# A change to a kernel

A Trainium2 kernel in raw Bass. Each change is traced through the code before it is run; then its result is given, and at the end why.

## The inputs

From the reference program:

~~~python
D_MODEL = 1024
BATCH = 1
SEQ = 256
DEPTH = 2
N_MEM = 256
HEAD_DIM = 64
ROT_DIM = HEAD_DIM // 4
ROPE_THETA = 500000.0
EPS = 1e-6
NEG_INF = -1e30
N_MIXERS = 3
A_HEADS = D_MODEL // HEAD_DIM
A_WIDTH = A_HEADS * HEAD_DIM
A_PATTERNS = ((128, 1), (512, 4), (2048, 16))
A_BLOCK = 64
B_HEADS = D_MODEL // (2 * HEAD_DIM)
B_WIDTH = B_HEADS * 2 * HEAD_DIM
B_QBLOCK = 128
C_HEADS = D_MODEL // HEAD_DIM
C_KV_HEADS = max(1, C_HEADS // 8)
C_GROUP = C_HEADS // C_KV_HEADS
C_Q_WIDTH = C_HEADS * HEAD_DIM
C_KV_WIDTH = C_KV_HEADS * HEAD_DIM
C_RADIUS = 128
C_BLOCK = 128
X_HEADS = 4
X_HEAD_DIM = D_MODEL // X_HEADS
_FF_RAW = -(-8 * D_MODEL // 3)
D_FF = -(-_FF_RAW // 256) * 256
N_A = len(range(0, DEPTH, N_MIXERS))
N_B = len(range(1, DEPTH, N_MIXERS))
N_C = len(range(2, DEPTH, N_MIXERS))
N_META = 16
DN_HEADS = 4
DN_DK = 128
DN_DV = 128
DN_KEY = DN_HEADS * DN_DK
DN_VAL = DN_HEADS * DN_DV
CONV_W = 4
CHUNK = 64
SA_HEADS = 8
SA_DH = 64
SA_W = SA_HEADS * SA_DH
def setup_inputs(seed=0):
    out = dict(first_inputs(seed))
    for name, value in second_inputs(seed + 1).items():
        if name != "x":
            out[name + "_2"] = value
    return out
def setup_inputs(seed=0):
    import zlib
    import numpy as np
    out = dict(_drawn_inputs(seed))
    spreads = {}
    factors = {'b_lam_q1': 5.668, 'dn_norm_g_2': 6.242, 'b_grp_2': 8.0, 'b_rtr_2': 4.083}
    for name, (base, spread) in spreads.items():
        noise = np.random.default_rng([zlib.crc32(name.encode()), seed]).standard_normal(out[name].shape)
        drawn = base * np.exp(spread * noise) if base else spread * noise
        out[name] = __import__('jax').numpy.asarray(drawn.astype(out[name].dtype))
    for name, factor in factors.items():
        out[name] = (out[name] * factor).astype(out[name].dtype)
    return out
~~~

## The kernel

This version passes the check below. Parts that the changes do not touch are left out, as marked.

~~~python
import math
from contextlib import ExitStack
import numpy as np
import concourse.bass as bass
# ... lines 5 to 10 stand in the diff
P = 128
DM = 1024
KT = DM // P
S1 = 256
META = 16
S2 = S1 + META
DEPTH = 2
DFF = 2816
FT = DFF // P
HD = 64
# ... lines 21 to 26 stand in the diff
             iq=3592, ik=4104, iw=4168)
# ... lines 28 to 40 left out
def offsets(widths):
    at, out = 0, {}
# ... lines 43 to 46 left out
def tables():
    i = np.arange(128)
    one = {k: np.zeros((128, w), np.float32) for k, w in TABLES.items()}
    two = {k: np.zeros((128, w), np.float32) for k, w in TABLES2.items()}
# ... lines 51 to 89 left out
def build(nc, A, out):
    ctx = ExitStack()
    with ctx:
        def sb(name, shape, dt=F32, stack=ctx):
            return stack.enter_context(nc.sbuf_tensor(name, shape, dt))
        def sem(name):
# ... lines 96 to 102 stand in the diff
        eps6 = sb("eps6", [P, 1])
# ... lines 104 to 125 stand in the diff
        invf = tab1[:, O1["invf"][0]:O1["invf"][0] + 1]
        maskA = tab1[:, O1["maskA"][0]:O1["maskA"][0] + 2 * S1]
        hx = hT[:, :, META:S2]
# ... lines 129 to 134 stand in the diff
        rmax = small[:, 0:12].rearrange("p (a c j) -> p a c j", a=3, c=2)
# ... lines 136 to 140 left out
        ps = ctx.enter_context(nc.psum_tensor("ps", [P, BANKS, BANK_W], F32))
# ... lines 142 to 179 left out
        ks = sb("ks", [P, 4, S2], stack=middle)
# ... lines 181 to 230 left out
        yacc = yT
# ... lines 232 to 237 stand in the diff
        rope_ready = sem("rope_ready")
# ... lines 239 to 245 left out
        u_ready = sem("u_ready")
        mem_u = sem("mem_u")
# ... lines 248 to 252 left out
        v_ready = sem("v_ready")
# ... lines 254 to 257 left out
        o_ready = sem("o_ready")
# ... lines 259 to 262 left out
        sub_done = sem("sub_done")
        silu_ready = sem("silu_ready")
        hid_ready = sem("hid_ready")
# ... lines 266 to 324 left out
        loop_full = [sem(f"loop_full{b}") for b in range(BANKS)]
        loop_free = [sem(f"loop_free{b}") for b in range(BANKS)]
# ... lines 327 to 335 left out
        tiles = {}
        turn = [0]
        def take(*key, bank=None):
            if bank is None:
                bank = turn[0] % BANKS
                turn[0] += 1
            use[bank] += 1
            tiles[key] = (bank, use[bank])
        slot_loads = [0] * SLOTS
# ... lines 345 to 355 stand in the diff
            last_tile[slot] = last
# ... lines 357 to 385 left out
        def cols(w, a, b):
            return w[:, a:b].rearrange("(k p) n -> p k n", p=P)
# ... lines 388 to 393 left out
        for l in range(DEPTH):
            kind = "AB"[l]
            w_in = A["a_w_in"][0] if l == 0 else A["b_w_in"][0]
            w_out = A["a_w_out"][0] if l == 0 else A["b_w_out"][0]
            n0 = 1 + 6 * l
# ... lines 399 to 453 stand in the diff
        ROT = [("sq", 4), ("sk", 4), ("iq", 4), ("ik", 1)]
# ... lines 455 to 478 left out
        for l in range(DEPTH):
            w2in = A["w_in_2"][l]
            take("sm", l)
            for nm, at in PROJ:
                for i in range(4):
                    take("c", l, at + i)
                chunk((nm, l), [(0, 8, 512, cols(w2in, SPLIT[nm], SPLIT[nm] + 512))], ("c", l, at + 3),
                      slot=PROJ.index((nm, at)))
# ... lines 487 to 554 left out
        def _(sp):
            sp.dma_start(tab1[:, :], A["tables1"]).then_inc(const_in, 16)
            sp.dma_start(xin, A["x"][0].rearrange("(t p) n -> p t n", p=P)).then_inc(x_in, 16)
            sp.dma_start(memin, A["mem"][0].rearrange("(t p) n -> p t n", p=P)).then_inc(mem_in, 16)
# ... lines 559 to 562 left out
            sp.dma_start(grows[112:113, 0, :], A["b_sub_g"]).then_inc(const_in, 16)
            for l in range(DEPTH):
                sp.dma_start(grows[0:48, 1 + l, :],
                             A["conv_w_2"][l].rearrange("w (t p) -> (w t) p", p=P)).then_inc(const_in, 16)
                sp.dma_start(grows[48:49, 1 + l, :], A["dn_norm_g_2"][l:l + 1]).then_inc(const_in, 16)
                for n, name in enumerate(("ln1_g_2", "ln1_b_2", "ln2_g_2", "ln2_b_2")):
                    sp.dma_start(grows[49 + 8 * n:57 + 8 * n, 1 + l, :],
                                 A[name][l].rearrange("(k p) -> k p", p=P)).then_inc(const_in, 16)
# ... lines 571 to 576 stand in the diff
                    sp.dma_start(small_w[:, :, at:at + n], cols(w, c0, c0 + n)).then_inc(small_in, 16)
                sp.dma_start(router_w[:, :, 0:4], cols(A["w_grp_2"][l], 0, 4)).then_inc(router_in, 16)
# ... lines 579 to 585 stand in the diff
                        for at, name, n in ((0, "b_grp_2", 4), (4, "b_rtr_2", NE), (36, "a_log_2", 4), (40, "dt_bias_2", 4)):
                            sp.dma_start(rows2[:, l, at:at + n], A[name][l:l + 1, :].to_broadcast([P, n])).then_inc(const2_in[0], 16)
                    sp.dma_start(meta_rows, A["meta_tokens_2"]).then_inc(meta_in, 16)
                    narrow_weights(0)
                    continue
                if slot == "experts":
                    l, before = parts, last
                    def expert_loads(g):
                        for s_ in range(SLOTS):
                            if s_ < 4:
                                for at, name in ((0, "w1_2"), (2048, "w3_2")):
                                    src = A[name][l, bass.ds(g * 4 + s_, 1)].rearrange("o (k p) n -> p (o k) n", p=P)
                                    sp.dma_start(ring[:, s_, at:at + 2048].rearrange("p (k n) -> p k n", k=KT), src)\
                                        .then_inc(loaded[s_], 16)
                            else:
                                src = A["w2_2"][l, bass.ds(g * 4 + 2 * (s_ - 4), 2)].rearrange("e (k p) n -> p (e k) n", p=P)
                                sp.dma_start(ring[:, s_, :].rearrange("p (k n) -> p k n", k=4), src).then_inc(loaded[s_], 16)
                            yield s_
                    for s_ in range(4):
                        b, u = tiles[before[s_]]
                        sp.wait_ge(full[b], u)
# ... lines 607 to 617 left out
                    if l == 0:
                        b, u = tiles[("rt", 0)]
                        sp.wait_ge(full[b], u)
                        narrow_weights(1)
                    continue
                if last is not None:
                    b, u = tiles[last]
                    sp.wait_ge(full[b], u)
                for at, k, width, src in parts:
                    sp.dma_start(ring[:, slot, at:at + k * width].rearrange("p (k n) -> p k n", k=k),
                                 src).then_inc(loaded[slot], 16)
            for t in range(2):
                sp.wait_ge(out_sb, 2 * t + 2)
                sp.dma_start(out[0, P * t:P * t + P, :], uT_flat[:, t, :]).then_inc(stored, 16)
            sp.wait_ge(stored, 32)
        @block.tensor
        def _(pe):
            def begin(*key):
                b, u = tiles[key]
                if u > 1:
                    pe.wait_ge(free[b], u - 1)
                return b
            def weights(*key):
# ... lines 641 to 653 stand in the diff
                for k in range(KT):
                    last = nc.tensor.matmul(ps[0:tn, b, :], src[:, k, t0:t0 + tn],
                                            ring[:, slot, k * 512:k * 512 + 512], start=(k == 0), stop=(k == KT - 1))
                last.then_inc(full[b], 1)
            def sum_squares(n, sem_, base, groups, width):
# ... lines 659 to 721 left out
            b = begin("gT")
            nc.tensor.transpose(ps[:, b, 0:113], grows[0:113, 0, :], ident[0:113, 0:113])
            for l in range(DEPTH):
                last = nc.tensor.transpose(ps[:, b, 113 + 81 * l:194 + 81 * l], grows[0:81, 1 + l, :], ident[0:81, 0:81])
# ... lines 726 to 732 stand in the diff
                p0 = 1 + 3 * l
# ... lines 734 to 759 stand in the diff
                if kind == "B":
                    pe.wait_ge(sub_sq, 1)
                    for c in range(4):
                        b = begin("sub", c)
# ... lines 764 to 816 stand in the diff
            b = begin("metaT")
# ... lines 818 to 820 left out
            def project2(key, slot, at, step, dst_n=S2):
# ... lines 822 to 838 left out
            for l in range(DEPTH):
# ... lines 840 to 894 left out
                    each_head(("vt", l, n), lambda b, h: nc.tensor.transpose(
                        ps[0:L, b, h * P:(h + 1) * P], cv_v[:, h, t0:t0 + L], ident))
# ... lines 897 to 1019 left out
                with nc.tensor.Fori(0, 8) as g:
                    first_step = pe.value_load(steps[0:1, l, bass.ds(g, 1)], min_val=0, max_val=1000)
                    end_step = pe.value_load(steps[0:1, l, bass.ds(g + 1, 1)], min_val=1, max_val=1000)
                    with nc.tensor.Fori(first_step, end_step) as s:
# ... lines 1024 to 1058 left out
                        for a in range(2):
                            b = begin_l(LB["down"][a], 1)
                            for f in range(2):
                                for j in range(4):
                                    at = ((j % 2) * 2 + f) * DM + a * 512
# ... lines 1064 to 1077 left out
            for t in range(2):
                for c in range(2):
                    b = begin("outT", t, c)
                    for a in range(4):
                        last = nc.tensor.transpose(ps[:, b, a * P:(a + 1) * P],
                                                   hx[:, 4 * c + a, t * P:(t + 1) * P], ident)
                    last.then_inc(full[b], 1)
        @block.scalar
        def _(act):
            def filled(*key):
# ... lines 1088 to 1093 stand in the diff
                                         ACT.Square).then_inc(sem_, 1)
            def root(key, width, scale, eps, dst):
                b = filled(*key)
                nc.scalar.activation(dst, ps[:, b, 0:width], ACT.Sqrt, bias=eps, scale=scale).then_inc(free[b], 1)
# ... lines 1098 to 1110 stand in the diff
                n = items(kind)
                def exps(m):
                    act.wait_ge(max_ready, base + m + 1)
                    for c in range(score_tiles(kind)):
                        if kind != "A":
                            b = filled("S", l, kind, m, c)
                        for j in range(2):
                            p = probs[:, m % 3, c, j * S1:(j + 1) * S1]
                            src = p if kind == "A" else ps[:, b, j * S1:(j + 1) * S1]
# ... lines 1120 to 1126 left out
                for m in range(n):
                    b = filled("T", l, kind, m)
                    nc.scalar.activation(probsT[:, m % 2, :], ps[:, b, :], ACT.Copy).then_inc(pt_ready, 1)
# ... lines 1130 to 1133 left out
            for c in range(4):
                b = filled("xT", c)
                nc.scalar.activation(hx[:, 2 * c:2 * c + 2, :], ps[:, b, :].rearrange("p (a t) -> p a t", a=2),
                                     ACT.Copy).then_inc(x_ready, 1)
                nc.scalar.drain().then_inc(free[b], 1)
            for c in range(4):
                b = filled("memT", c)
                nc.scalar.activation(memn[:, 2 * c:2 * c + 2, :], ps[:, b, :].rearrange("p (a t) -> p a t", a=2),
                                     ACT.Copy)
                nc.scalar.drain().then_inc(free[b], 1)
            b = filled("gT")
            nc.scalar.activation(gains[:, :], ps[:, b, 0:275], ACT.Copy).then_inc(gain_cols, 1)
# ... lines 1146 to 1151 stand in the diff
            nc.scalar.activation(lam_parts[:, 2:4], lam_parts[:, 0:2], ACT.Exp).then_inc(lam_exp, 1)
            for l in range(DEPTH):
# ... lines 1154 to 1161 left out
                for g in range(8):
                    b = filled("qk", l, g)
# ... lines 1164 to 1174 stand in the diff
                    for a in range(2):
                        ins = nc.scalar.activation(sq[:, 4 * a:4 * a + 4, 0:S1], oT[:, 4 * a:4 * a + 4, 0:S1], ACT.Square)
                    ins.then_inc(sub_sq, 1)
                    for c in range(4):
                        b = filled("sub", c)
                        nc.scalar.activation(yT[:, 2 * c:2 * c + 2, 0:S1], ps[:, b, :].rearrange("p (a t) -> p a t", a=2),
                                             ACT.Sqrt, bias=eps6[:, :], scale=1.0 / P).then_inc(sub_std, 1)
# ... lines 1182 to 1197 stand in the diff
                for g in range(4):
                    b = filled("xq", l, g)
# ... lines 1200 to 1208 stand in the diff
                for c in range(11):
                    b = filled("g", l, c)
# ... lines 1211 to 1218 stand in the diff
            act.wait_ge(zeros2, 1)
            def copy_out(key, dst, src, sem_, **kw):
                b = filled(*key)
                nc.scalar.activation(dst, src(b), ACT.Copy, **kw).then_inc(sem_, 1)
# ... lines 1223 to 1225 left out
            for l in range(DEPTH):
                b = filled("sm", l)
                nc.scalar.activation(tok[:, 0:2, :], ps[:, b, 0:32].rearrange("p (n c) -> p n c", n=2), ACT.Copy)
                nc.scalar.activation(tok[0:16, 2, :], ps[0:16, b, 32:48], ACT.Copy).then_inc(tok_ready, 1)
# ... lines 1230 to 1329 left out
                with nc.scalar.Fori(0, 8) as g:
                    first_step = act.value_load(steps[0:1, l, bass.ds(g, 1)], min_val=0, max_val=1000)
                    end_step = act.value_load(steps[0:1, l, bass.ds(g + 1, 1)], min_val=1, max_val=1000)
                    with nc.scalar.Fori(first_step, end_step) as s:
                        def copy_l(b, nth, dst, src, sem_):
                            act.wait_ge(loop_full[b], s * L_USES[b] + nth)
                            nc.scalar.activation(dst, src, ACT.Copy).then_inc(sem_, 1)
# ... lines 1337 to 1351 left out
            for t in range(2):
                for c in range(2):
                    b = filled("outT", t, c)
# ... lines 1355 to 1360 stand in the diff
                for lv in range(7):
# ... lines 1362 to 1375 left out
        def _(dve):
            def settle():
                nc.vector.drain()
            def filled(*key):
                b, u = tiles[key]
                dve.wait_ge(full[b], u)
# ... lines 1382 to 1395 stand in the diff
                nc.vector.reciprocal(rstd[:, 0:S1], std[:, 0:S1])
                settle()
                for k in range(KT):
                    nc.vector.scalar_tensor_tensor(out=yT[:, k, 0:S1], in0=yT[:, k, 0:S1], scalar=gains[:, col + k:col + k + 1],
                                                   in1=rstd[:, 0:S1], op0=ALU.mult, op1=ALU.mult)
                settle()
                nc.vector.tensor_tensor(hx[:, :, :], hx[:, :, :], yT[:, :, 0:S1], ALU.add).then_inc(h_ready, 1)
            def attention(l, kind):
# ... lines 1404 to 1406 left out
                def maxima(m):
                    s = m % 3
                    settle()
                    for c in range(score_tiles(kind)):
                        b = filled("S", l, kind, m, c)
                        src = ps[:, b, :]
                        if kind == "A":
                            nc.vector.tensor_tensor(probs[:, s, 0, :], src, maskA, ALU.add).then_inc(free[b], 1)
                            settle()
                            src = probs[:, s, 0, :]
# ... lines 1417 to 1420 left out
                def normalise(m):
# ... lines 1422 to 1429 left out
                    for j in range(2):
                        p = probs[:, s, 0, j * S1:(j + 1) * S1]
                        ins = nc.vector.tensor_scalar(p, p, rden[:, s, 0, j:j + 1], None, ALU.mult)
                    if kind == "B":
                        settle()
                        for j in range(2):
                            p = probs[:, s, 0, j * S1:(j + 1) * S1]
                            p1 = probs[:, s, 1, j * S1:(j + 1) * S1]
                            ins = nc.vector.scalar_tensor_tensor(out=p, in0=p1, scalar=rden[:, s, 1, j:j + 1], in1=p,
                                                                 op0=ALU.mult, op1=ALU.add)
                    ins.then_inc(p_ready, 1)
                def heads_out(m):
                    if kind == "A":
                        if m % 2 == 0:
# ... lines 1444 to 1457 stand in the diff
# ... lines 1458 to 1490 left out
            for a in range(2):
                ins = nc.vector.reduce_sum(lam_parts[:, a:a + 1], lamv[:, 2 * a, :], AX.X)
# ... lines 1493 to 1505 left out
            for l in range(DEPTH):
# ... lines 1507 to 1509 left out
                for g in range(8):
                    b = filled("rot", l, g)
                    qk = (qT if g < 4 else kT)[:, 2 * (g % 4):2 * (g % 4) + 2, :]
# ... lines 1513 to 1517 left out
                    nc.vector.tensor_tensor(qk, qk, tmp, ALU.add).then_inc(qk_ready, 1)
                    settle()
                attention(l, kind)
                if kind == "B":
                    dve.wait_ge(sub_std, 4)
# ... lines 1523 to 1537 stand in the diff
                pre_norm(n0 + 4, 80 + 8 * l)
                for c in range(11):
# ... lines 1540 to 1548 stand in the diff
            def per_head(x, L, w):
# ... lines 1550 to 1567 left out
            for l in range(DEPTH):
# ... lines 1569 to 1580 left out
                for i in range(12):
# ... lines 1582 to 1584 left out
                    for w in range(1, 4):
                        settle()
                        c = G0 + 12 * w + i
                        ins = nc.vector.scalar_tensor_tensor(out=x, in0=conv_in[:, i, w:w + S2], scalar=gains[:, c:c + 1], in1=x,
# ... lines 1589 to 1899 left out
~~~

## The check

Each version is built for the chip and then run in the instruction-level simulator with its race detector on. The run must end, and the outputs must be finite and agree with the reference within bounds. A version can fail by a data race, a semaphore race, a deadlock, NaN or inf, wrong values, a read of memory that it has not written, or a refusal by the build. The simulator fills memory that was never written with NaN and refuses most reads of bytes that still belong to an earlier tile.

## Change 1, to the kernel above

~~~diff
--- before.py
+++ after.py
@@ -5,6 +5,7 @@
 from concourse import mybir
 F32 = mybir.dt.float32
 I32 = mybir.dt.int32
+F32R = mybir.dt.float32r
 ALU = mybir.AluOpType
 ACT = mybir.ActivationFunctionType
 AX = mybir.AxisListType
@@ -21,6 +22,7 @@
 SLOTS = 6
 SLOT_W = 4096
 BANKS = 8
+RAW, HIGH = 6, 4
 BANK_W = 512
 NEG = -1e30
 SPLIT = dict(dq=0, dk=512, dv=1024, dz=1536, db=2048, da=2052, sq=2056, sk=2568, sv=3080,
@@ -96,7 +98,13 @@
             return ctx.enter_context(nc.semaphore(name))
         O1, W1 = offsets(TABLES)
         O2, W2 = offsets(TABLES2)
-        ring = sb("weight_ring", [P, SLOTS, SLOT_W])
+        twins = {}
+        def two_views(name, shape, stack=ctx):
+            with ExitStack() as once:
+                x = sb(name, shape, stack=once)
+            twins[name] = sb(name + "_12", shape, F32R, stack=stack)
+            return x
+        ring = two_views("weight_ring", [P, SLOTS, SLOT_W])
         hT = sb("hT", [P, KT, S2])
         tab1 = sb("tables1", [P, W1])
         ones = sb("ones", [P, P])
@@ -104,22 +112,27 @@
         gains = sb("gains", [P, 113 + 2 * 81])
         std = sb("std", [P, S2])
         rstd = sb("rstd", [P, S2])
-        uT = sb("uT", [P, KT, S2])
+        uT = two_views("uT", [P, KT, S2])
         yT = sb("yT", [P, KT, S2])
         sq = sb("sq", [P, KT, S2])
-        oT = sb("oT", [P, KT, S2])
+        oT = two_views("oT", [P, KT, S2])
         first = ExitStack()
         memn = sb("memn", [P, KT, S1], stack=first)
-        probs = sb("probs", [P, 3, 2, 2 * S1], stack=first)
-        probsT = sb("probsT", [P, 2, 2 * S1], stack=first)
+        probs = two_views("probs", [P, 3, 2, 2 * S1], stack=first)
+        probsT = two_views("probsT", [P, 2, 2 * S1], stack=first)
         rope = sb("rope", [P, 2, S1], stack=first)
         rot_tmp = sb("rot_tmp", [P, 2 * S1], stack=first)
         small = sb("small", [P, 64], stack=first)
         lamv = sb("lamv", [P, 4, HD], stack=first)
         pos_i = sb("pos_i", [P, S1], I32, stack=first)
         grows = sb("gain_rows", [P, 3, P], stack=first)
-        qkv = sb("qkv", [P, 3, KT * S1], stack=first)
+        qkv = two_views("qkv", [P, 3, KT * S1], stack=first)
         first.close()
+        bays = ring[:, :, :].rearrange("p s n -> p (s n)").rearrange("p (b n) -> p b n", b=RAW + HIGH + 2)
+        raw, high = bays[:, 0:RAW], bays[:, RAW:RAW + HIGH]
+        uH, oH = (bays[:, RAW + HIGH + a].rearrange("p (k t) -> p k t", k=KT) for a in range(2))
+        def r12(x):
+            return bass.AP(tensor=twins[x.tensor.name], offset=x.offset, ap=x.ap)
         ident = tab1[:, O1["ident"][0]:O1["ident"][0] + P]
         rot1 = tab1[:, O1["rot1"][0]:O1["rot1"][0] + P]
         rot2 = tab1[:, O1["rot2"][0]:O1["rot2"][0] + P]
@@ -129,6 +142,11 @@
         qT = qkv[:, 0, :].rearrange("p (k t) -> p k t", k=KT)
         kT = qkv[:, 1, :].rearrange("p (k t) -> p k t", k=KT)
         vt = qkv[:, 2, :].rearrange("p (t n) -> p t n", t=2)
+        probs_tiles = probs[:, :, :, :].rearrange("p a c (j t) -> p (a c j) t", j=2)
+        probsT_tiles = probsT[:, :, :].rearrange("p a (j t) -> p (a j) t", j=2)
+        def hidH(f, n=1):
+            area, f = (probs_tiles, f) if f < 12 else (probsT_tiles, f - 12) if f < 16 else (oH, f - 16)
+            return area[:, f:f + n, :]
         hid = qkv[:, :, :].rearrange("p a n -> p (a n)")[:, 0:FT * S1].rearrange("p (f t) -> p f t", f=FT)
         flat = lambda x: x[:, :, :].rearrange("p k t -> p (k t)")[:, 0:2 * DM].rearrange("p (t n) -> p t n", t=2)
         xin, memin, uT_flat = flat(yT), flat(oT), flat(uT)
@@ -232,6 +250,10 @@
         full = [sem(f"psum_full{b}") for b in range(BANKS)]
         free = [sem(f"psum_free{b}") for b in range(BANKS)]
         loaded = [sem(f"weights_loaded{s}") for s in range(SLOTS)]
+        bay_loaded = [sem(f"bay_loaded{b}") for b in range(RAW)]
+        full.append(sem("down_part"))
+        high_ready = sem("high_ready")
+        rest_ready = sem("rest_ready")
         const_in = sem("const_in")
         memset_done = sem("memset_done")
         gain_cols = sem("gain_cols")
@@ -345,11 +367,13 @@
         chunks = {}
         chunk_order = []
         last_tile = [None] * SLOTS
-        slot_turn = [0]
+        bay_order = []
+        bay_of = {}
+        parts_used = [0]
+        def bay_chunk(key, src, last, k=KT):
+            bay_of[key] = len(bay_order)
+            bay_order.append((k, src, last))
         def chunk(key, parts, last, slot=None):
-            if slot is None:
-                slot = slot_turn[0] % SLOTS
-                slot_turn[0] += 1
             slot_loads[slot] += 16 * len(parts)
             chunks[key] = (slot, slot_loads[slot])
             chunk_order.append((slot, parts, last_tile[slot]))
@@ -399,55 +423,56 @@
             take("norm", n0)
             for what, g in rotary_order():
                 take(what, l, g)
-            for c in range(2):
-                for t in range(2):
-                    take("v", l, c, t)
             for c in range(4):
-                chunk(("qk", l, c), [(0, 8, 512, cols(w_in, 512 * c, 512 * c + 512))], ("qk", l, 2 * c + 1))
-            for c in range(2):
-                chunk(("v", l, c), [(0, 8, 512, cols(w_in, 2048 + 512 * c, 2560 + 512 * c))], ("v", l, c, 1))
+                take("v", l, c)
+            for g in range(8):
+                bay_chunk(("qk", l, g), cols(w_in, 256 * g, 256 * g + 256), ("qk", l, g))
+            for c in range(4):
+                bay_chunk(("v", l, c), cols(w_in, 2048 + 256 * c, 2304 + 256 * c), ("v", l, c))
             plan_attention(l, kind)
             if kind == "B":
                 for c in range(4):
                     take("sub", c)
             for g in range(4):
                 take("o", l, g)
-            for c in range(2):
-                chunk(("o", l, c), [(0, 8, 512, cols(w_out, 512 * c, 512 * c + 512))], ("o", l, 2 * c + 1))
+                bay_chunk(("o", l, g), cols(w_out, 256 * g, 256 * g + 256), ("o", l, g))
             take("norm", n0 + 1)
             wkv = A["x_wkv"][l]
             for g in range(4):
                 take("mk", l, g)
-            for c in range(2):
-                chunk(("mk", l, c), [(0, 8, 512, cols(wkv, 512 * c, 512 * c + 512))], ("mk", l, 2 * c + 1))
-            for c in range(2):
-                for t in range(2):
-                    take("mv", l, c, t)
-                chunk(("mv", l, c), [(0, 8, 512, cols(wkv, 1024 + 512 * c, 1536 + 512 * c))], ("mv", l, c, 1))
+                bay_chunk(("mk", l, g), cols(wkv, 256 * g, 256 * g + 256), ("mk", l, g))
+            for c in range(4):
+                take("mv", l, c)
+                bay_chunk(("mv", l, c), cols(wkv, 1024 + 256 * c, 1280 + 256 * c), ("mv", l, c))
             take("norm", n0 + 2)
             for g in range(4):
                 take("xq", l, g)
-            for c in range(2):
-                chunk(("xq", l, c), [(0, 8, 512, cols(A["x_wq"][l], 512 * c, 512 * c + 512))], ("xq", l, 2 * c + 1))
+                bay_chunk(("xq", l, g), cols(A["x_wq"][l], 256 * g, 256 * g + 256), ("xq", l, g))
             plan_attention(l, "X")
             for g in range(4):
                 take("xo", l, g)
-            for c in range(2):
-                chunk(("xo", l, c), [(0, 8, 512, cols(A["x_wo"][l], 512 * c, 512 * c + 512))], ("xo", l, 2 * c + 1))
+                bay_chunk(("xo", l, g), cols(A["x_wo"][l], 256 * g, 256 * g + 256), ("xo", l, g))
             take("norm", n0 + 3)
             take("norm", n0 + 4)
             gu = A["w_gate_up"][l]
             for c in range(11):
                 take("g", l, c)
                 take("u", l, c)
-                chunk(("gu", l, c), [(0, 8, 256, cols(gu, 256 * c, 256 * c + 256)),
-                                     (2048, 8, 256, cols(gu, DFF + 256 * c, DFF + 256 * c + 256))], ("u", l, c))
+                bay_chunk(("g", l, c), cols(gu, 256 * c, 256 * c + 256), ("g", l, c))
+                bay_chunk(("u", l, c), cols(gu, DFF + 256 * c, DFF + 256 * c + 256), ("u", l, c))
             wd = A["w_down"][l]
             for g in range(4):
                 take("d", l, g)
-                chunk(("d", l, g, 0), [(0, 16, 256, cols(wd[0:2048], 256 * g, 256 * g + 256))], ("d", l, g))
-                chunk(("d", l, g, 1), [(0, 6, 256, cols(wd[2048:DFF], 256 * g, 256 * g + 256))], ("d", l, g))
+                for a in range(3):
+                    last = ("d", l, g)
+                    if a < 2:
+                        last = ("part", l, g, a)
+                        parts_used[0] += 1
+                        tiles[last] = (BANKS, parts_used[0])
+                    k0, k1 = 8 * a, min(8 * a + 8, FT)
+                    bay_chunk(("d", l, g, a), cols(wd[P * k0:P * k1], 256 * g, 256 * g + 256), last, k1 - k0)
             take("norm", n0 + 5)
+        last_tile = [("d", 1, 3)] * SLOTS
         take("metaT")
         chunk_order.append(("second", None, None))
         PROJ = [("dq", 0), ("dk", 4), ("dv", 8), ("dz", 12)]
@@ -571,6 +596,12 @@
             sp.dma_start(pos_i[:, :], A["positions"][0:1, :].to_broadcast([P, S1])).then_inc(const_in, 16)
             for n, name in enumerate(("b_lam_q1", "b_lam_k1", "b_lam_q2", "b_lam_k2")):
                 sp.dma_start(lamv[:, n, :], A[name].to_broadcast([P, HD])).then_inc(const_in, 16)
+            for n, (k, src, _) in enumerate(bay_order):
+                if n >= RAW:
+                    b, u = tiles[bay_order[n - RAW][2]]
+                    sp.wait_ge(full[b], u)
+                sp.dma_start(raw[:, n % RAW, 0:k * 256].rearrange("p (k n) -> p k n", k=k), src)\
+                    .then_inc(bay_loaded[n % RAW], 16)
             def narrow_weights(l):
                 w = A["w_in_2"][l]
                 for at, c0, n in ((0, SPLIT["ik"], 64), (64, SPLIT["ik"], 72), (136, SPLIT["db"], 8)):
@@ -579,7 +610,7 @@
                 sp.dma_start(router_w[:, :, 4:36], cols(A["w_rtr_2"][l], 0, NE)).then_inc(router_in, 16)
             for slot, parts, last, *more in chunk_order:
                 if slot == "second":
-                    b, u = tiles[("xo", 1, 3)]
+                    b, u = tiles[("d", 1, 3)]
                     sp.wait_ge(full[b], u)
                     sp.dma_start(tab2[:, :], A["tables2"]).then_inc(const2_in[0], 16)
                     for l in range(DEPTH):
@@ -641,13 +672,33 @@
                 s, n = chunks[key]
                 pe.wait_ge(loaded[s], n)
                 return s
-            def project(key, slot, at, step, src, ks, width=S1, two=2):
+            def split_weights(*key):
+                n = bay_of[key]
+                pe.wait_ge(rest_ready, n + 1)
+                return r12(high[:, n % HIGH, :]), r12(raw[:, n % RAW, :])
+            def split_products(o, wa, xa, **kw):
+                (wh, wr), (xh, xr) = wa, xa
+                start, stop = kw["start"], kw["stop"]
+                nc.tensor.matmul(o, wh, xh, start=start, stop=False)
+                nc.tensor.matmul(o, wh, xr, start=False, stop=False)
+                return nc.tensor.matmul(o, wr, xh, start=False, stop=stop)
+            def project(key, src):
+                w = split_weights(*key)
                 b = begin(*key)
-                for nt in range(two):
-                    for k in range(ks):
-                        last = nc.tensor.matmul(ps[:, b, nt * width:(nt + 1) * width],
-                                                ring[:, slot, at + k * step + nt * P:at + k * step + nt * P + P],
-                                                src(k), start=(k == 0), stop=(k == ks - 1))
+                for nt in range(2):
+                    for k in range(KT):
+                        at = k * 256 + nt * P
+                        last = split_products(ps[:, b, nt * S1:(nt + 1) * S1], [x[:, at:at + P] for x in w],
+                                              src(k), start=(k == 0), stop=(k == KT - 1))
+                last.then_inc(full[b], 1)
+            def project_values(key):
+                w = split_weights(*key)
+                b = begin(*key)
+                for t in range(2):
+                    for k in range(KT):
+                        last = split_products(ps[:, b, t * S1:(t + 1) * S1],
+                                              [r12(x[:, k, t * P:(t + 1) * P]) for x in (uH, uT)],
+                                              [x[:, k * 256:k * 256 + 256] for x in w], start=(k == 0), stop=(k == KT - 1))
                 last.then_inc(full[b], 1)
             def project_tok(key, slot, src, t0, tn):
                 b = begin(*key)
@@ -726,7 +777,10 @@
             last.then_inc(full[b], 1)
             pe.wait_ge(memset_done, 1)
             sum_squares(0, pre_sq, 0, 2, S1)
-            u_of = lambda k: uT[:, k, 0:S1]
+            def u_of(k):
+                return r12(uH[:, k, :]), r12(uT[:, k, 0:S1])
+            def o_src(k):
+                return r12(oH[:, k, :]), r12(oT[:, k, 0:S1])
             for l in range(DEPTH):
                 kind = "AB"[l]
                 n0 = 1 + 6 * l
@@ -734,26 +788,23 @@
                 def u_tiles(p):
                     seen = set()
                     def src(k):
-                        if k not in seen:
+                        if k % 2 == 0 and k not in seen:
                             seen.add(k)
-                            pe.wait_ge(u_ready, 8 * p + k + 1)
-                        return uT[:, k, 0:S1]
+                            pe.wait_ge(u_ready, 4 * p + k // 2 + 1)
+                        return u_of(k)
                     return src
                 sum_squares(n0, pre_sq, 2 * p0, 2, S1)
                 src = u_tiles(p0 - 1)
                 for what, g in rotary_order():
                     if what == "qk":
-                        s = weights("qk", l, g // 2)
-                        project(("qk", l, g), s, 256 * (g % 2), 512, src, KT)
+                        project(("qk", l, g), src)
                     else:
                         pe.wait_ge(q_raw, 8 * l + g + 1)
                         b = begin("rot", l, g)
                         qk = (qT if g < 4 else kT)[:, 2 * (g % 4):2 * (g % 4) + 2, :].rearrange("p a t -> p (a t)")
                         nc.tensor.matmul(ps[:, b, :], rot1, qk, start=True, stop=True).then_inc(full[b], 1)
-                for c in range(2):
-                    s = weights("v", l, c)
-                    for t in range(2):
-                        project_tok(("v", l, c, t), s, uT, t * P, P)
+                for c in range(4):
+                    project_values(("v", l, c))
                 pe.wait_ge(qk_ready, 8 * l + 8)
                 pe.wait_ge(v_ready, 8 * l + 4)
                 attention(l, kind)
@@ -764,53 +815,45 @@
                         nc.tensor.matmul(ps[:, b, :].rearrange("p (a t) -> p a t", a=2), ones[:, :],
                                          sq[:, 2 * c:2 * c + 2, 0:S1], start=True, stop=True).then_inc(full[b], 1)
                     pe.wait_ge(sub_done, 1)
-                o_src = lambda k: oT[:, k, 0:S1]
                 if kind == "A":
                     pe.wait_ge(o_ready, 8)
                 for g in range(4):
-                    s = weights("o", l, g // 2)
-                    project(("o", l, g), s, 256 * (g % 2), 512, o_src, KT)
+                    project(("o", l, g), o_src)
                 sum_squares(n0 + 1, post_sq, 4 * (3 * l), 4, S1)
                 pe.wait_ge(mem_u, l + 1)
                 for g in range(4):
-                    s = weights("mk", l, g // 2)
-                    project(("mk", l, g), s, 256 * (g % 2), 512, u_of, KT)
-                for c in range(2):
-                    s = weights("mv", l, c)
-                    for t in range(2):
-                        project_tok(("mv", l, c, t), s, uT, t * P, P)
+                    project(("mk", l, g), u_of)
+                for c in range(4):
+                    project_values(("mv", l, c))
                 sum_squares(n0 + 2, pre_sq, 2 * (p0 + 1), 2, S1)
                 src = u_tiles(p0)
                 for g in range(4):
-                    s = weights("xq", l, g // 2)
-                    project(("xq", l, g), s, 256 * (g % 2), 512, src, KT)
+                    project(("xq", l, g), src)
                 pe.wait_ge(xqk_raw, 8 * l + 8)
                 pe.wait_ge(v_ready, 8 * l + 8)
                 attention(l, "X")
                 pe.wait_ge(o_ready, O_DONE[(l, "X")])
                 for g in range(4):
-                    s = weights("xo", l, g // 2)
-                    project(("xo", l, g), s, 256 * (g % 2), 512, o_src, KT)
+                    project(("xo", l, g), o_src)
                 sum_squares(n0 + 3, post_sq, 4 * (3 * l + 1), 4, S1)
                 sum_squares(n0 + 4, pre_sq, 2 * (p0 + 2), 2, S1)
                 src = u_tiles(p0 + 1)
                 for c in range(11):
-                    s = weights("gu", l, c)
-                    project(("g", l, c), s, 0, 256, src, KT)
-                    project(("u", l, c), s, 2048, 256, src, KT)
+                    project(("g", l, c), src)
+                    project(("u", l, c), src)
                 for g in range(4):
-                    s = weights("d", l, g, 0)
-                    s1 = weights("d", l, g, 1)
                     b = begin("d", l, g)
-                    for nt in range(2):
-                        for k in range(FT):
-                            if g == 0 and nt == 0 and k % 2 == 0:
-                                pe.wait_ge(hid_ready, 11 * l + k // 2 + 1)
-                            sl, kk = (s, k) if k < 16 else (s1, k - 16)
-                            last = nc.tensor.matmul(ps[:, b, nt * S1:(nt + 1) * S1],
-                                                    ring[:, sl, kk * 256 + nt * P:kk * 256 + nt * P + P],
-                                                    hid[:, k, :], start=(k == 0), stop=(k == FT - 1))
-                    last.then_inc(full[b], 1)
+                    for a in range(3):
+                        w = split_weights("d", l, g, a)
+                        for nt in range(2):
+                            for k in range(8 * a, min(8 * a + 8, FT)):
+                                if g == 0 and nt == 0 and k % 2 == 0:
+                                    pe.wait_ge(hid_ready, 11 * l + k // 2 + 1)
+                                at = (k - 8 * a) * 256 + nt * P
+                                last = split_products(ps[:, b, nt * S1:(nt + 1) * S1], [x[:, at:at + P] for x in w],
+                                                      (r12(hidH(k)[:, 0, :]), r12(hid[:, k, :])),
+                                                      start=(k == 0 and nt == 0), stop=(k == FT - 1 and nt == 1))
+                        last.then_inc(full[b] if a == 2 else full[BANKS], 1)
                 sum_squares(n0 + 5, post_sq, 4 * (3 * l + 2), 4, S1)
             pe.wait_ge(const2_in[0], 16 * 9)
             pe.wait_ge(meta_in, 16)
@@ -1088,6 +1131,21 @@
                 b, u = tiles[key]
                 act.wait_ge(full[b], u)
                 return b
+            split = [0]
+            def high_until(last):
+                while split[0] < len(bay_order):
+                    n = split[0]
+                    if last is not None and n >= HIGH and n - HIGH > max(i for i, c in enumerate(bay_order) if c[2] == last):
+                        return
+                    if last is None and n >= HIGH:
+                        return
+                    if n >= HIGH:
+                        b, u = tiles[bay_order[n - HIGH][2]]
+                        act.wait_ge(full[b], u)
+                    act.wait_ge(bay_loaded[n % RAW], 16 * (n // RAW + 1))
+                    w = bay_order[n][0] * 256
+                    nc.scalar.activation(r12(high[:, n % HIGH, 0:w]), raw[:, n % RAW, 0:w], ACT.Copy).then_inc(high_ready, 1)
+                    split[0] += 1
             def squares_of(src, width, sem_):
                 for a in range(2):
                     nc.scalar.activation(sq[:, 4 * a:4 * a + 4, 0:width], src[:, 4 * a:4 * a + 4, :],
@@ -1098,13 +1156,25 @@
             def norm_root(n):
                 root(("norm", n), S1, 1.0 / DM, eps6[:, :], std[:, 0:S1])
                 nc.scalar.drain().then_inc(std_ready, 1)
+            def values_out(name, l):
+                for c in range(4):
+                    b = filled(name, l, c)
+                    nc.scalar.activation(vt[:, :, 256 * c:256 * c + 256], ps[:, b, :].rearrange("p (t n) -> p t n", t=2),
+                                         ACT.Copy).then_inc(v_ready, 1)
+                    nc.scalar.drain().then_inc(free[b], 1)
+                    high_until((name, l, c))
             def branch_out(name, l):
                 for g in range(4):
+                    if name == "d":
+                        for a in range(2):
+                            high_until(("part", l, g, a))
                     b = filled(name, l, g)
                     y = ps[:, b, :].rearrange("p (a t) -> p a t", a=2)
                     nc.scalar.activation(yT[:, 2 * g:2 * g + 2, 0:S1], y, ACT.Copy)
                     nc.scalar.activation(sq[:, 2 * g:2 * g + 2, 0:S1], y, ACT.Square).then_inc(post_sq, 1)
                     nc.scalar.drain().then_inc(free[b], 1)
+                    if g < 3:
+                        high_until((name, l, g))
             def attention(l, kind):
                 base = {"A": 0, "B": 20, "X": 16 if l == 0 else 28}[kind]
                 scale = 1.0 / 16 if kind == "X" else 0.125
@@ -1146,6 +1216,7 @@
             nc.scalar.drain().then_inc(free[b], 1)
             squares_of(memn, S1, pre_sq)
             norm_root(0)
+            high_until(None)
             act.wait_ge(rope_args, 1)
             nc.scalar.activation(rope[:, :, :], rope[:, :, :], ACT.Sin).then_inc(rope_ready, 1)
             act.wait_ge(lam_args, 1)
@@ -1164,11 +1235,8 @@
                     dst = (qT if g < 4 else kT)[:, 2 * (g % 4):2 * (g % 4) + 2, :].rearrange("p a t -> p (a t)")
                     nc.scalar.activation(dst, ps[:, b, :], ACT.Copy).then_inc(q_raw, 1)
                     nc.scalar.drain().then_inc(free[b], 1)
-                for c in range(2):
-                    for t in range(2):
-                        b = filled("v", l, c, t)
-                        nc.scalar.activation(vt[:, t, 512 * c:512 * c + 512], ps[:, b, :], ACT.Copy).then_inc(v_ready, 1)
-                        nc.scalar.drain().then_inc(free[b], 1)
+                    high_until(("qk", l, g))
+                values_out("v", l)
                 attention(l, kind)
                 if kind == "B":
                     act.wait_ge(o_ready, O_DONE[(l, kind)])
@@ -1182,16 +1250,14 @@
                         nc.scalar.drain().then_inc(free[b], 1)
                 branch_out("o", l)
                 norm_root(n0 + 1)
+                high_until(("o", l, 3))
                 for g in range(4):
                     b = filled("mk", l, g)
                     dst = kT[:, 2 * g:2 * g + 2, :].rearrange("p a t -> p (a t)")
                     nc.scalar.activation(dst, ps[:, b, :], ACT.Copy).then_inc(xqk_raw, 1)
                     nc.scalar.drain().then_inc(free[b], 1)
-                for c in range(2):
-                    for t in range(2):
-                        b = filled("mv", l, c, t)
-                        nc.scalar.activation(vt[:, t, 512 * c:512 * c + 512], ps[:, b, :], ACT.Copy).then_inc(v_ready, 1)
-                        nc.scalar.drain().then_inc(free[b], 1)
+                    high_until(("mk", l, g))
+                values_out("mv", l)
                 act.wait_ge(h_ready, 3 * l + 1)
                 squares_of(hx, S1, pre_sq)
                 norm_root(n0 + 2)
@@ -1200,9 +1266,11 @@
                     dst = qT[:, 2 * g:2 * g + 2, :].rearrange("p a t -> p (a t)")
                     nc.scalar.activation(dst, ps[:, b, :], ACT.Copy).then_inc(xqk_raw, 1)
                     nc.scalar.drain().then_inc(free[b], 1)
+                    high_until(("xq", l, g))
                 attention(l, "X")
                 branch_out("xo", l)
                 norm_root(n0 + 3)
+                high_until(("xo", l, 3))
                 act.wait_ge(h_ready, 3 * l + 2)
                 squares_of(hx, S1, pre_sq)
                 norm_root(n0 + 4)
@@ -1211,8 +1279,10 @@
                     nc.scalar.activation(hid[:, 2 * c:2 * c + 2, :], ps[:, b, :].rearrange("p (a t) -> p a t", a=2),
                                          ACT.Silu).then_inc(silu_ready, 1)
                     nc.scalar.drain().then_inc(free[b], 1)
+                    high_until(("g", l, c))
                 branch_out("d", l)
                 norm_root(n0 + 5)
+                high_until(("d", l, 3))
             b = filled("metaT")
             nc.scalar.activation(hT[:, :, 0:META], ps[:, b, 0:128].rearrange("p (k t) -> p k t", k=KT), ACT.Copy).then_inc(meta_ready, 1)
             nc.scalar.drain().then_inc(free[b], 1)
@@ -1355,6 +1425,10 @@
                     nc.scalar.activation(uT_flat[:, t, 512 * c:512 * c + 512], ps[:, b, :], ACT.Copy).then_inc(out_sb, 1)
         @block.gpsimd
         def _(pool):
+            for n, (k, _, _) in enumerate(bay_order):
+                pool.wait_ge(high_ready, n + 1)
+                w = raw[:, n % RAW, 0:k * 256]
+                nc.gpsimd.tensor_tensor(r12(w), w, r12(high[:, n % HIGH, 0:k * 256]).bitcast(F32), ALU.subtract).then_inc(rest_ready, 1)
             for l in range(DEPTH):
                 if l == 0:
                     pool.wait_ge(const2_in[0], 16 * 9)
@@ -1382,14 +1456,26 @@
                 return b
             def over(x, n):
                 return x.unsqueeze(1).broadcast_to([P, n, x.shape[-1]])
+            def split_in_place(x, xh):
+                settle()
+                nc.vector.tensor_copy(r12(xh), x)
+                settle()
+                return nc.vector.tensor_tensor(r12(x), x, r12(xh).bitcast(F32), ALU.subtract)
+            def split_out(x, xh, src):
+                settle()
+                nc.vector.tensor_copy(r12(xh), src)
+                settle()
+                return nc.vector.tensor_tensor(r12(x), src, r12(xh).bitcast(F32), ALU.subtract)
             def pre_norm(n, col):
                 settle()
                 dve.wait_ge(std_ready, n + 1)
                 nc.vector.reciprocal(rstd[:, 0:S1], std[:, 0:S1])
                 settle()
-                for k in range(KT):
-                    nc.vector.scalar_tensor_tensor(out=uT[:, k, 0:S1], in0=hx[:, k, :], scalar=gains[:, col + k:col + k + 1],
-                                                   in1=rstd[:, 0:S1], op0=ALU.mult, op1=ALU.mult).then_inc(u_ready, 1)
+                for a in range(0, KT, 2):
+                    for k in (a, a + 1):
+                        nc.vector.scalar_tensor_tensor(out=uT[:, k, 0:S1], in0=hx[:, k, :], scalar=gains[:, col + k:col + k + 1],
+                                                       in1=rstd[:, 0:S1], op0=ALU.mult, op1=ALU.mult)
+                    split_in_place(uT[:, a:a + 2, 0:S1], uH[:, a:a + 2, :]).then_inc(u_ready, 1)
             def post_norm(n, col):
                 settle()
                 dve.wait_ge(std_ready, n + 1)
@@ -1444,14 +1530,14 @@
                             return
                         b, u = tiles[("V", l, kind, m - 1)]
                         dve.wait_ge(full[b], u)
-                        nc.vector.tensor_copy(oT[:, m // 2, 0:S1], ps[:, b, 0:S1]).then_inc(o_ready, 1)
+                        split_out(oT[:, m // 2, 0:S1], oH[:, m // 2, :], ps[:, b, 0:S1]).then_inc(o_ready, 1)
                     elif kind == "B":
                         b = filled("V", l, kind, m)
                         nc.vector.tensor_copy(oT[:, m, 0:S1], ps[:, b, 0:S1]).then_inc(o_ready, 1)
                     else:
                         b = filled("V", l, kind, m)
-                        nc.vector.tensor_copy(oT[:, 2 * m:2 * m + 2, 0:S1],
-                                              ps[:, b, :].rearrange("p (a t) -> p a t", a=2)).then_inc(o_ready, 1)
+                        split_out(oT[:, 2 * m:2 * m + 2, 0:S1], oH[:, 2 * m:2 * m + 2, :],
+                                  ps[:, b, :].rearrange("p (a t) -> p a t", a=2)).then_inc(o_ready, 1)
                     nc.vector.drain().then_inc(free[b], 1)
                 maxima(0)
                 maxima(1)
@@ -1523,15 +1609,16 @@
                     nc.vector.reciprocal(yT[:, :, 0:S1], yT[:, :, 0:S1])
                     settle()
                     nc.vector.scalar_tensor_tensor(out=oT[:, :, 0:S1], in0=oT[:, :, 0:S1], scalar=gains[:, 112:113],
-                                                   in1=yT[:, :, 0:S1], op0=ALU.mult, op1=ALU.mult).then_inc(sub_done, 1)
-                b, u = tiles[("v", l, 1, 1)]
+                                                   in1=yT[:, :, 0:S1], op0=ALU.mult, op1=ALU.mult)
+                    split_in_place(oT[:, :, 0:S1], oH[:, :, :]).then_inc(sub_done, 1)
+                b, u = tiles[("v", l, 3)]
                 dve.wait_ge(full[b], u)
                 for k in range(KT):
-                    ins = nc.vector.tensor_scalar(uT[:, k, 0:S1], memn[:, k, :], gains[:, 48 + 8 * l + k:49 + 8 * l + k],
-                                                  None, ALU.mult)
-                ins.then_inc(mem_u, 1)
+                    nc.vector.tensor_scalar(uT[:, k, 0:S1], memn[:, k, :], gains[:, 48 + 8 * l + k:49 + 8 * l + k],
+                                            None, ALU.mult)
+                split_in_place(uT[:, :, 0:S1], uH[:, :, :]).then_inc(mem_u, 1)
                 post_norm(n0 + 1, 16 + 8 * l)
-                filled("mv", l, 1, 1)
+                filled("mv", l, 3)
                 pre_norm(n0 + 2, 32 + 8 * l)
                 attention(l, "X")
                 post_norm(n0 + 3, 64 + 8 * l)
@@ -1540,9 +1627,9 @@
                     dve.wait_ge(silu_ready, 11 * l + c + 1)
                     b = filled("u", l, c)
                     h2 = hid[:, 2 * c:2 * c + 2, :]
-                    nc.vector.tensor_tensor(h2, h2, ps[:, b, :].rearrange("p (a t) -> p a t", a=2),
-                                            ALU.mult).then_inc(hid_ready, 1)
+                    nc.vector.tensor_tensor(h2, h2, ps[:, b, :].rearrange("p (a t) -> p a t", a=2), ALU.mult)
                     nc.vector.drain().then_inc(free[b], 1)
+                    split_in_place(h2, hidH(2 * c, 2)).then_inc(hid_ready, 1)
                 post_norm(n0 + 5, 96 + 8 * l)
             def h4(b, L0, L1):
                 return heads(ps[:, b, :])[0:L0, :, 0:L1]
~~~

### Trace

1. Hunks in order.
- `F32R`, `RAW, HIGH = 6, 4`: constants.
- `two_views`: an F32 tensor is freed at once and an F32R twin of the same shape is allocated, for ring, uT, oT, probs, probsT, qkv.
- `bays`: ring cut into 12 bays; `r12` rebuilds an AP on the twin.
- `hidH`: high parts of hid placed in probs, probsT, oH.
- Semaphores `bay_loaded[0..5]`, `full[8]`, `high_ready`, `rest_ready`.
- Planning: 256-column `bay_chunk`s; "d" in three parts; `last_tile` set to ("d",1,3).
- SP: bay loads; "second" waits on ("d",1,3).
- PE: `split_weights`, `split_products`, `project`, `project_values`, new `u_ready` count, new "d" loop.
- ACT: `high_until`, `values_out`, calls in each phase.
- Pool: residual subtract.
- DVE: `split_in_place`, `split_out` on uT, oT, hid.

2. Shapes. The ring holds 6×4096 = 24576 elements; 12 bays of 2048. raw is bays 0-5, high 6-9, uH 10, oH 11, each [8,256]. A chunk has k×256 ≤ 2048. Twins add no space if the allocator reuses the freed address. hidH(2c,2): f 0-10 in probs_tiles (12 tiles), 12 and 14 in probsT_tiles (4), 16-20 map to oH 0-5. No pair straddles an area.

3. Chunk numbers, layer 0: qk 0-7, v 8-11, o 12-15, mk 16-19, mv 20-23, xq 24-27, xo 28-31, g/u 32-53 (g c = 32+2c, u c = 33+2c), d 54-65. Layer 1 adds 66. The chain for chunk n: SP waits `full` of chunk n-6; ACT waits `full` of chunk n-4 and `bay_loaded[n%6] >= 16*(n//6+1)`; Pool waits `high_ready >= n+1`; PE waits `rest_ready >= n+1`. n=6: bay 0, 32, after PE finished chunk 0, which followed Pool's write of raw 0. n=131: bay 5, 16×22 = 352. One DMA per bay semaphore is in flight. Reuse of raw and high is ordered.

4. Does ACT produce each high before blocking on something that needs it? `high_until(None)` gives 0-3. After ("qk",g) up to g+4, so 11 after g=7. values_out gives up to 15. branch_out "o" g<3 gives up to 18, and after norm_root 19. mk gives 23, mv 27, xq 31, xo 34 then 35. After ("g",c), last = 32+2c, up to 36+2c; for n = 36+2c ACT waits on ("g",c), for 35+2c on ("u",c-1), both earlier on PE. c=10 reaches 56. In "d": part (0,0)=54 gives 57 (waits ("u",10)) and 58; part (0,1) gives 59; ("d",0) gives 60; at the end ("d",3)=65 gives 69, layer 1's qk 0-3. For layer 1 the loop ends at len 132. PE's order in `rotary_order()` is left out; ACT at "qk" g has chunks up to g+3 ready. `full[8]` counts 1..16 in PE order l, g, a, matching `parts_used`. No cycle appears.

5. `u_ready`: four increments per pre_norm; PE waits 4p + k//2 + 1 at even k. p = 0,1,2 in layer 0 (p0=1), 3,4,5 in layer 1; last wait 24 equals the total. `v_ready`: 4 per values_out, so 4, 8, 12, 16 match 8l+4 and 8l+8. `hid_ready` still 11 per layer, now after the split.

6. The "d" accumulation. `start=(k == 0 and nt == 0)` fires once per bank. The Trainium skill, PSUM — Partial Sum Buffer, states that a first matmul clears the written bits of the whole bank on the 32-partition quadrants it writes (here all four), and that a later group on disjoint columns overwrites where bits are clear. The sums are right. In `project`, nt=0 completes before nt=1 starts, so the second start harms nothing.

7. Overwrites of uT/uH. mem_u split waits ("v",l,3), the last reader. pre_norm(n0+2) follows `filled("mv", l, 3)`. pre_norm(n0+4) follows X attention, after xq. The next layer's pre_norm follows post_norm(n0+5), after all g/u. Closed.

8. oH and hidH. Could hid highs clobber live data? DVE writes hidH after post_norm(n0+3), whose `std_ready` follows PE's "xo" and the X attention, the last readers of oH, probs, probsT. Layer 1 rewrites probs only after post_norm(n0+5), which follows "d". In kind B, ACT squares oT, then `sub_std` reaches DVE before the in-place split; PE waits `sub_done`. `split_out` reads PSUM twice with one PSUM input each, and the `drain().then_inc(free[b])` follows. Split ops have `settle()` before each dependent read.

9. Second phase. Ring loads wait on ("d",1,3), PE's last read of the bays; Pool's and ACT's last accesses precede it through `rest_ready`. The expert block's `before` list is built in left-out lines.

10. Names. Weights land through `raw` (F32 name); ACT writes `r12(high)`; Pool reads it as `r12(...).bitcast(F32)` and writes `r12(w)`; PE reads only twins. For uH, uT, oH, oT, hid and hidH, PE's reads in the split products are of twin bytes last written under the twin name. Now the reverse. Layer 0 X attention leaves `r12(oT)` written; layer 1 kind B writes `oT` by F32 name before ACT and DVE read it. uT is always rewritten by F32 name before `split_in_place` reads x. probs, qT, kT, vt are rewritten by F32 name in layer 1. SP rewrites `raw` before ACT reads it. Each read follows a write under its own name. The F32 tensors' contexts are closed at once; tensors on `first` are likewise used after `first.close()`, so released handles are in use throughout, and address equality of twin and original rests on the allocator, which is not printed.

11. Legality. Pool touches SBUF only. DMAs target the F32 name, so no cast is asked of SP; the Trainium skill, DMA: Bandwidth & Descriptors, notes a float32r destination would cast. Matmul operands are both F32R, outputs 256 fp32 columns within a bank, 128 partitions. ACT, DVE and Pool write F32R outputs; the Trainium skill does not say whether each engine may, nor how it rounds.

12. x = xh + xr with xr = x − xh; the products wh·xh + wh·xr + wr·xh drop only wr·xr, which is small. In `project_values`, the stationary pair (uH, uT) and moving pair (high, raw) follow the same pattern, and output [t, 256 columns] maps to `vt[:, :, 256c:256c+256]`.

13. Weighing. No certain fault follows from the printed lines. The riskiest new access is SP's reload of raw bay n%6 over bytes Pool and PE use, closed by `sp.wait_ge(full[b], u)` on chunk n−6; next is hidH over probs and oH, closed through `std_ready`. Remaining risk lies in the build's treatment of F32R outputs and of the twin aliasing. The forecast is a pass.

Verdict before the run: it passes the check (chance of passing: 66 in 100).

### Result

The version passed the check.

## Why change 1 passed

A near version read memory that it had not written, or went out of bounds:

~~~text
RuntimeError: Attempt to read data for sbuf tensor weight_ring (id: 6) accessed memory that's potentially conflicting with
  - weight_ring_12 (line 96, 
~~~

From that version to this one:

~~~diff
--- before.py
+++ after.py
@@ -1429,5 +1429,5 @@
                 pool.wait_ge(high_ready, n + 1)
                 w = raw[:, n % RAW, 0:k * 256]
-                nc.gpsimd.tensor_tensor(r12(w), w, high[:, n % HIGH, 0:k * 256], ALU.subtract).then_inc(rest_ready, 1)
+                nc.gpsimd.tensor_tensor(r12(w), w, r12(high[:, n % HIGH, 0:k * 256]).bitcast(F32), ALU.subtract).then_inc(rest_ready, 1)
             for l in range(DEPTH):
                 if l == 0:
@@ -1461,10 +1461,10 @@
                 nc.vector.tensor_copy(r12(xh), x)
                 settle()
-                return nc.vector.tensor_tensor(r12(x), x, xh, ALU.subtract)
+                return nc.vector.tensor_tensor(r12(x), x, r12(xh).bitcast(F32), ALU.subtract)
             def split_out(x, xh, src):
                 settle()
                 nc.vector.tensor_copy(r12(xh), src)
                 settle()
-                return nc.vector.tensor_tensor(r12(x), src, xh, ALU.subtract)
+                return nc.vector.tensor_tensor(r12(x), src, r12(xh).bitcast(F32), ALU.subtract)
             def pre_norm(n, col):
                 settle()
~~~

The easiest place to break is the naming of aliased bytes. `two_views` gives the ring two names, `weight_ring` and `weight_ring_12`. The rule comes from the check and the message: the simulator refuses most reads under one name of bytes last written under the other.

The high parts are written only through the twin: ScalarE writes `r12(high[:, n % HIGH, 0:w])`, and VectorE runs `tensor_copy(r12(xh), x)`. `high`, `uH` and `oH` are all cut from `bays`, which is the ring.

The near version subtracted plain `high[:, n % HIGH, 0:k * 256]` and plain `xh`, so for `high`, `uH` and `oH` it read `weight_ring` where `weight_ring_12` had last written. That is the pair of tensors in the message. The message names no instruction; likely it is GpSimd's subtract for the first chunk or the split into `uH`.

This version reads `r12(high[...]).bitcast(F32)` and `r12(xh).bitcast(F32)`: the twin's name, with fp32 as the read type. The other input is safe under the plain name: `w` was just filled by the DMA into `raw`, and `x` by an F32 write. Order is the same in both versions, through `pool.wait_ge(high_ready, n + 1)` and `settle()`.

How the chip rounds F32R outputs is not run.

The trace in hindsight. Step 10 decided it by matching reads to writes under the same name, GpSimd's bitcast read included; it did not list VectorE's like read of `r12(xh)`, which the near version also had under the plain name. Step 13 ranked the reload of a raw bay as riskiest; the near version shows the naming was the closer danger.

Steps 4 and 9 rested on left-out lines (`rotary_order()`, the `before` list). Steps 2 and 10 rested on the unprinted allocator. Step 10 omitted `probsT` and the second phase's reads of `uT` and `oT`.

The pass settles that the build accepts F32R outputs on ScalarE, VectorE and GpSimd, and that the simulator's values stay within bounds. The near version's message shows the ring and its twin overlap.

To carry over. When a change gives one SBUF range two tensor names, list for every read the name of the last write to those bytes. Where the dtype must differ, read through the writer's name with a `bitcast`.
